# A change to a kernel

A Trainium2 kernel in raw Bass. Each change is traced through the code before it is run; then its result is given, and at the end why.

## The inputs

From the reference program:

~~~python
D_MODEL = 1024
BATCH = 1
SEQ = 256
DEPTH = 2
GRID_W = 64
CTX_LEN = 256
CONV_W = 256
CONV_K = 31
RET_HEADS = 6
RET_DK = 32
RET_DV = 64
RET_W = RET_HEADS * RET_DV
RET_CHUNK = 128
RET_GN_EPS = 1e-5
MLA_HEADS = 6
MLA_Q_RANK = 192
MLA_KV_RANK = 128
MLA_D_NOPE = 64
MLA_D_ROPE = 32
MLA_D_V = 64
MLA_W = MLA_HEADS * MLA_D_V
MLA_SCALE = (MLA_D_NOPE + MLA_D_ROPE) ** -0.5
Q_BLOCK = 128
MIX_W = CONV_W + RET_W + MLA_W
ROPE_DIM = 32
ROPE_PAIRS = ROPE_DIM // 4
ROPE_BASE = 10000.0
N_EXPERTS = 16
N_GROUPS = 4
EXPERTS_PER_GROUP = N_EXPERTS // N_GROUPS
TOP_K = 2
D_EXPERT = 256
EPS = 1e-6
IN_SIZES = (2 * CONV_W, RET_HEADS * RET_DK, RET_HEADS * RET_DK, RET_W, RET_W, RET_W,
            MLA_Q_RANK, MLA_KV_RANK, MLA_D_ROPE)
IN_COLS = 2 * CONV_W + 2 * RET_HEADS * RET_DK + 3 * RET_W + MLA_Q_RANK + MLA_KV_RANK + MLA_D_ROPE
kernel_name = "hymba_conv_retnet_mla_groupmoe_dit"
_drawn_inputs = setup_inputs
def setup_inputs(seed: int = 0) -> dict:
    key = jax.random.key(seed)
    ks = jax.random.split(key, 24)
    f32 = jnp.float32
    def nrm(k, shape, scale):
        return jax.random.normal(k, shape, f32) * scale
    D = D_MODEL
    return {
        "x": nrm(ks[0], (BATCH, SEQ, D), 1.0),
        "c": nrm(ks[1], (BATCH, D), 1.0),
        "ctx": nrm(ks[2], (BATCH, CTX_LEN, D), 1.0),
        "c_ctx": nrm(ks[3], (D,), 1.0),
        "ada_w": nrm(ks[4], (DEPTH, D, 6 * D), 0.5 * D ** -0.5),
        "ada_b": nrm(ks[5], (DEPTH, 6 * D), 0.02),
        "norm1_w": 1.0 + nrm(ks[6], (DEPTH, D), 0.05),
        "norm2_w": 1.0 + nrm(ks[7], (DEPTH, D), 0.05),
        "w_in": nrm(ks[8], (DEPTH, D, IN_COLS), D ** -0.5),
        "conv_dw": nrm(ks[9], (DEPTH, CONV_K, CONV_W), CONV_K ** -0.5),
        "conv_b": nrm(ks[10], (DEPTH, CONV_W), 0.02),
        "conv_ln_w": 1.0 + nrm(ks[11], (DEPTH, CONV_W), 0.05),
        "conv_ln_b": nrm(ks[12], (DEPTH, CONV_W), 0.02),
        "mla_q_norm_w": 1.0 + nrm(ks[13], (DEPTH, MLA_Q_RANK), 0.05),
        "mla_w_uq": nrm(ks[14], (DEPTH, MLA_Q_RANK, MLA_HEADS * (MLA_D_NOPE + MLA_D_ROPE)), MLA_Q_RANK ** -0.5),
        "mla_kv_norm_w": 1.0 + nrm(ks[15], (DEPTH, MLA_KV_RANK), 0.05),
        "mla_w_ukv": nrm(ks[16], (DEPTH, MLA_KV_RANK, MLA_HEADS * (MLA_D_NOPE + MLA_D_V)), MLA_KV_RANK ** -0.5),
        "w_out": nrm(ks[17], (DEPTH, MIX_W, D), MIX_W ** -0.5),
        "router_w": nrm(ks[18], (D, N_EXPERTS), D ** -0.5),
        "router_bias": nrm(ks[19], (N_EXPERTS,), 0.01),
        "moe_w_gate": nrm(ks[20], (DEPTH, N_EXPERTS, D, D_EXPERT), D ** -0.5),
        "moe_w_up": nrm(ks[21], (DEPTH, N_EXPERTS, D, D_EXPERT), D ** -0.5),
        "moe_w_down": nrm(ks[22], (DEPTH, N_EXPERTS, D_EXPERT, D), D_EXPERT ** -0.5),
        "final_norm_w": 1.0 + nrm(ks[23], (D,), 0.05),
    }
def setup_inputs(seed=0):
    import zlib
    import numpy as np
    out = dict(_drawn_inputs(seed))
    spreads = {}
    factors = {'conv_b': 8.0,
     'conv_ln_w': 2.747,
     'conv_ln_b': 5.76,
     'mla_q_norm_w': 8.0,
     'mla_kv_norm_w': 8.0}
    for name, (base, spread) in spreads.items():
        noise = np.random.default_rng([zlib.crc32(name.encode()), seed]).standard_normal(out[name].shape)
        drawn = base * np.exp(spread * noise) if base else spread * noise
        out[name] = __import__('jax').numpy.asarray(drawn.astype(out[name].dtype))
    for name, factor in factors.items():
        out[name] = (out[name] * factor).astype(out[name].dtype)
    return out
~~~

## The kernel

This version passes the check below. Parts that the changes do not touch are left out, as marked.

~~~python
from contextlib import ExitStack
import concourse.bass as bass
from concourse import mybir
P = 128
D = 1024
DEPTH = 2
SEQ = 256
NT = 4
KD = D // P
CONV_W, CONV_K = 256, 31
HEADS, RET_DK, RET_DV = 6, 32, 64
CHUNK_PAD = SEQ + CONV_K - 1
Q_RANK, KV_RANK, D_NOPE, D_ROPE, D_V = 192, 128, 64, 32, 64
# ... lines 14 to 16 left out
N_GROUPS = N_EXPERTS // EPG
EPS, GN_EPS = 1e-6, 1e-5
QKW, VW = 2 * HEADS * RET_DK, HEADS * RET_DV
# ... lines 20 to 22 left out
SLOTS = (N_GROUPS + 1) * GROUP_SLOTS
SLOT_W = D + N_EXPERTS
# ... lines 25 to 30 left out
CONV_U, QK_U, V_U, LAT_U, GF_U, GB_U = range(6)
UNIT_COLS = [(0, 512), (512, QKW), (896, VW), (2048, LATW), (1280, VW), (1664, VW)]
N_WSLOT = 3
SCALE_Q, SHIFT_Q, GATE_Q = 0, 1, 2
MOD_UNITS = [(SHIFT_Q, 0), (SHIFT_Q, 1), (SCALE_Q, 0), (SCALE_Q, 1), (GATE_Q, 0), (GATE_Q, 1)]
def gamma(h):
    return 1.0 - 2.0 ** (-5.0 - h)
# ... lines 38 to 53 left out
        for slot, unit in [(c, ("out", l, c)) for c in range(2)] + \
# ... lines 55 to 63 left out
def build(nc, dram, out):
    units, in_slot, layer_ends, mods = plan()
    unit_at = {u: n for n, u in enumerate(units)}
    mod_at = {m: n for n, m in enumerate(mods)}
    slot_at = {n: (j, ns.index(n)) for j, ns in enumerate(in_slot) for n in ns}
    ada_per_layer = 12
# ... lines 70 to 73 left out
    def before(l, per):
        return sum(per[:l])
    with ExitStack() as ctx:
        def sb(name, shape, dt=F32):
            return ctx.enter_context(nc.sbuf_tensor(name, shape, dt))
        def sem(name):
            return ctx.enter_context(nc.semaphore(name))
        ps = ctx.enter_context(nc.psum_tensor("ps", [P, 8, 512], F32))
        wring = sb("wring", [P, N_WSLOT, 4096])
        x = sb("x", [P, NT, D])
# ... lines 84 to 90 stand in the diff
        v_mla = sb("v_mla", [P, NT, HEADS * D_V])
        o_mla = sb("o_mla", [P, NT, HEADS * D_V])
        stage = sb("stage", [P, 1536])
        tmp = sb("tmp", [P, 768])
        w_uq = sb("w_uq", [P, 2, HEADS * D_QK])
        w_ukv = sb("w_ukv", [P, HEADS * P])
        cqT = sb("cqT", [P, 2, 512])
        ckvT = sb("ckvT", [P, 512])
        sel = sb("sel", [P, 2, P])
        ident = sb("ident", [P, P])
        ones_mean = sb("ones_mean", [P, P])
        rope = sb("rope", [P, 2, 2, D_ROPE])
# ... lines 103 to 121 left out
        tri = sb("tri", [P, P])
# ... lines 123 to 130 left out
        norm_w = work1[:, D:2 * D]
        v_ret = tokens[:, 0:NT * VW].rearrange("p (t n) -> p t n", t=NT)
        gate_act = tokens[:, NT * VW:3 * NT * VW].rearrange("p (f t n) -> p f t n", f=2, t=NT)
# ... lines 134 to 136 left out
        zero_rows = tokens[:, 0:SLOT_W]
        slot_hT = hT_buf[:, :].rearrange("p (b c k n) -> p b c k n", b=2, c=2, k=KD)
# ... lines 139 to 145 stand in the diff
        conv_in = work2[:, 0:2 * 2 * CHUNK_PAD].rearrange("p (c s n) -> p c s n", c=2, s=2)
        conv_sq = work2[:, 0:1024].rearrange("p (c n) -> p c n", c=2)
# ... lines 148 to 153 left out
        qk_tok = stage[:, 0:NT * QKW].rearrange("p (t n) -> p t n", t=NT)
# ... lines 155 to 166 left out
        def unit_view(n):
            kind = units[n][0]
            cols = UNIT_COLS[units[n][2]][1] if kind == "in" else 512
            return wring[:, slot_at[n][0], 0:KD * cols].rearrange("p (k n) -> p k n", k=KD)
        def mod_rows(l, a, u):
            if a == 0:
                held = (v_mla, o_mla)[u // 3][:, :, :].rearrange("p t n -> p (t n)")
                return held[:, u % 3 * 512:u % 3 * 512 + 512]
            if u >= 4:
# ... lines 176 to 181 stand in the diff
        s_small = sem("s_small")
        s_wslot = [sem(f"s_wslot{j}") for j in range(N_WSLOT)]
# ... lines 184 to 191 left out
        s_ada_rows = sem("s_ada_rows")
        s_ada_bc = sem("s_ada_bc")
        s_mod = sem("s_mod")
# ... lines 195 to 201 left out
        s_sig = sem("s_sig")
        s_glu = sem("s_glu")
        s_pad = sem("s_pad")
        s_proj_ps = sem("s_proj_ps")
        s_proj = sem("s_proj")
        s_qk_rope = sem("s_qk_rope")
        s_qkT_ps = sem("s_qkT_ps")
        s_qkT = sem("s_qkT")
# ... lines 210 to 213 left out
        s_latT = sem("s_latT")
# ... lines 215 to 218 left out
        s_csq = sem("s_csq")
        s_cvar_ps = sem("s_cvar_ps")
# ... lines 221 to 226 stand in the diff
        s_retT = sem("s_retT")
        s_retT_ps = sem("s_retT_ps")
# ... lines 229 to 284 left out
        slots = nc.dram_tensor("slots", (SLOTS, SLOT_W), F32, kind="Internal").ap()
        y_slots = nc.dram_tensor("y_slots", (SLOTS, D), F32, kind="Internal").ap()
# ... lines 287 to 293 stand in the diff
            return sum(NORM_TILES[:l]) + (0, 4, 4 + NQ[l])[a] if l < DEPTH else sum(NORM_TILES)
        PROJ_JOBS = [[(u, t) for u in (QK_U, V_U, LAT_U, GF_U, GB_U) for t in range(NT if u < GF_U else NQ[l])]
                     for l in range(DEPTH)]
        per_proj = [len(j) for j in PROJ_JOBS]
        MLA_JOBS = [[("k", h) for h in range(HEADS)] + [("v", t) for t in range(NT)] +
                    [("q", t, half) for t in range(NQ[l]) for half in range(2)] for l in range(DEPTH)]
        per_mla = [len(j) for j in MLA_JOBS]
        ATTN = [[(t, h) for t in range(NQ[l]) for h in range(HEADS)] for l in range(DEPTH)]
# ... lines 302 to 312 left out
        def w_wait(eng, n):
            slot, turn = slot_at[n]
            eng.wait_ge(s_wslot[slot], 16 * (turn + 1))
# ... lines 316 to 327 left out
        def _(sp):
            def load_unit(n):
                u = units[n]
                l = u[1]
                slot, turn = slot_at[n]
                if turn:
                    last = in_slot[slot][turn - 1]
                    if last < layer_ends[0] <= n:
                        sp.wait_ge((s_gu_used, s_gu_used, s_dn_used)[slot], EPG * groups_before(1))
                    else:
                        sp.wait_ge(*freed(last))
                if u[0] == "ada":
                    a, j = u[2], u[3]
                    q, half = MOD_UNITS[j]
# ... lines 342 to 350 left out
                elif u[0] == "in":
                    c0, w = UNIT_COLS[u[2]]
# ... lines 353 to 413 left out
            for l in range(DEPTH):
# ... lines 415 to 427 left out
                for n in range(layer_ends[l - 1] if l else 0, layer_ends[l]):
# ... lines 429 to 433 left out
                    if units[n] == ("ada", l + 1, 0, 1):
                        load_norm_w(l + 1, 0)
# ... lines 436 to 443 stand in the diff
                            (r_bias[:, :], dram["router_bias"].rearrange("(a n) -> a n", a=1).to_broadcast([P, N_EXPERTS])),
                        ):
                            sp.dma_start(dst, src).then_inc(s_const, 16)
                        sp.wait_ge(s_fill, 1)
                        for j in range(SLOTS // P):
                            sp.dma_start(slots[j * P:(j + 1) * P, :], zero_rows).then_inc(s_filled, 16)
# ... lines 450 to 452 left out
            sp.wait_ge(s_mod, len(mods))
            sp.dma_start(norm_w, dram["final_norm_w"].rearrange("(a n) -> a n", a=1).to_broadcast([P, D])).then_inc(s_normw, 16)
            for t in range(2):
                sp.wait_ge(s_final, t + 1)
                sp.dma_start(out[0, t * P:(t + 1) * P, :], h_tok[:, (norm_base(DEPTH, 0) + t) % 2, :]).then_inc(s_out, 16)
# ... lines 458 to 465 stand in the diff
            per = lambda a, b: sum(4 if i < NQ[a] else 2 for i in range(b))
            return sum(per(a, NT) for a in range(l)) + per(l, t)
        @block.tensor
        def _(pe):
            T = nc.tensor
            def modulate(l, a, u):
# ... lines 472 to 474 left out
                if n >= 2:
                    pe.wait_ge(s_ada_rows, n - 1)
                for step in range(2):
                    for strip in range(4):
                        k = 2 * strip + step
                        last = T.matmul(ps[32 * strip:32 * strip + 32, (6 if a and u < 4 else 0) + n % 2, :], c_pad[:, k, :], w[:, k, :],
                                        start=(step == 0), stop=(step == 1),
                                        tile_position=(0, 32 * strip))
                last.then_inc(s_ada_part, 1)
            def broadcast(l, a, u):
                pe.wait_ge(s_ada_rows, ada_at(l, a, u) + 1)
                for s in range(2):
                    if (l, a, u, s) in mod_at:
                        b = mod_at[(l, a, u, s)]
                        if b >= 2:
                            pe.wait_ge(s_mod, b - 1)
# ... lines 491 to 503 left out
            def project_conv(l):
# ... lines 505 to 508 left out
                pe.wait_ge(s_ada_rows, l * ada_per_layer + (6 if l else 4))
                pe.wait_ge(s_mod, mod_at[(l, 0, 4, 0)])
# ... lines 511 to 516 left out
            def project(l, us):
                for i, (u, t) in enumerate(PROJ_JOBS[l]):
# ... lines 519 to 525 left out
                    if i >= 2:
                        pe.wait_ge(s_proj, j - 1)
# ... lines 528 to 531 left out
            def transpose_qk(l):
                for t in range(NT):
                    if t < 2:
                        pe.wait_ge(s_qk_rope, 2 * l + t + 1)
                    else:
                        pe.wait_ge(s_proj, before(l, per_proj) + t + 1)
                        pe.wait_ge(s_qkT, 2 * (NT * l + t - 1))
# ... lines 539 to 543 left out
            def transpose_latents(l):
                pe.wait_ge(s_qkT, 2 * NT * (l + 1))
                for t in range(NT):
                    pe.wait_ge(s_lat_norm, NT * l + t + 1)
                    if t >= 2:
                        pe.wait_ge(s_latT, lat_evacs(l, t - 1))
                    for f, (c0, w) in enumerate(((0, 96), (96, 96), (192, 128), (320, 32))):
                        if f < 2 and t >= NQ[l]:
                            continue
                        last = T.transpose(ps[0:w, 6 + t % 2, f * P:(f + 1) * P], lat_tok[:, t, c0:c0 + w], ident[:, :])
# ... lines 554 to 609 stand in the diff
                for i in range(2):
                    for h in range(HEADS):
                        bank, c0 = RET_BANKS[i][h // 4]
                        c0 += h % 4 * P
                        last = T.transpose(ps[:, bank, c0:c0 + P], retT[:, h, tok(i)], ident[:, :])
                    last.then_inc(s_retT_ps, 1)
            def conv_mean(l):
                for f in range(2):
                    pe.wait_ge(s_mask[f], before(l, per_ret) + HEADS)
# ... lines 619 to 629 left out
            def mla_job(l, i):
                job = MLA_JOBS[l][i]
                j = before(l, per_mla) + i
                bank = 2 + j % 2
# ... lines 634 to 642 left out
                else:
                    _, t, half = job
# ... lines 645 to 664 left out
            def attention(l):
# ... lines 666 to 673 left out
                def scores(i):
                    t, h = items[i]
                    if i >= 2:
                        pe.wait_ge(s_exp, n0 + i - 1)
                    keys = slice(0, 512) if t < 2 else slice(SEQ, 512)
                    T.matmul(ps[:, (n0 + i) % 2, 0:keys.stop - keys.start], qT[:, h, tok(t)], KT[:, h, keys],
                             start=True, stop=True).then_inc(s_score_ps, 1)
# ... lines 681 to 904 left out
            pe.wait_ge(s_cond, 16 * N_COND)
# ... lines 906 to 912 left out
            pe.wait_ge(s_x, 16 * N_X)
            for l in range(DEPTH):
# ... lines 915 to 920 left out
                pe.wait_ge(s_glu, 2 * (l + 1))
                pe.wait_ge(s_sig, 2 * (l + 1))
# ... lines 923 to 928 left out
                for u in (4, 5):
                    modulate(l, 1, u)
# ... lines 931 to 936 stand in the diff
                pe.wait_ge(s_small, 16 * N_SMALL * (l + 1))
                for i in range(10):
# ... lines 939 to 964 left out
        def _(act):
            S = nc.scalar
            steps = [0]
            def chain(ins):
                steps[0] += 1
                ins.then_inc(s_act, 1)
                act.wait_ge(s_act, steps[0])
# ... lines 972 to 983 left out
            def square_sums(l, a, tiles):
                for t in tiles:
# ... lines 986 to 992 left out
                    S.activation(square_junk, x[:, t, :], ACT.Square, accum_out=rstd[:, t:t + 1]).then_inc(s_sumsq, 1)
            def copy_hT(l, a, tiles):
                for t in tiles:
                    i = norm_base(l, a) + t
                    for b in range(2):
# ... lines 998 to 1001 left out
                        S.activation(dst, ps[:, 6 + b, :].rearrange("p (k n) -> p k n", k=4),
                                     ACT.Copy).then_inc(s_hT, 1)
            def project(l, us):
                dst = {QK_U: qk_tok, V_U: v_ret, LAT_U: lat_tok}
                for i, (u, t) in enumerate(PROJ_JOBS[l]):
                    if u not in us:
                        continue
                    j = before(l, per_proj) + i
# ... lines 1010 to 1015 stand in the diff
                    else:
                        S.activation(gate_act[:, u - GF_U, t, :], got, ACT.Silu).then_inc(s_proj, 1)
                    if u == LAT_U:
                        act.wait_ge(s_proj, j + 1)
                        if NT * l + t:
                            act.wait_ge(s_lat_sq, NT * l + t)
                        if t < NQ[l]:
                            chain(S.activation(junk, lat_tok[:, t, 0:Q_RANK], ACT.Square,
# ... lines 1024 to 1026 left out
            def copy_qkT(l):
                for t in range(NT):
# ... lines 1029 to 1031 left out
                    S.activation(qkT[:, f0::2, tok(t)], got[:, f0::2, :], ACT.Copy).then_inc(s_qkT, 1)
                    S.activation(qkT[0:64, f0 + 1::2, tok(t)], got[0:64, f0 + 1::2, :], ACT.Copy).then_inc(s_qkT, 1)
            def copy_latT(l):
                act.wait_ge(s_small, 16 * N_SMALL * (l + 1))
                for t in range(NT):
                    act.wait_ge(s_latT_ps, NT * l + t + 1)
                    bank = 6 + t % 2
                    if t < NQ[l]:
                        for k in range(2):
                            S.activation(cqT[0:96, k, tok(t)], ps[0:96, bank, k * P:(k + 1) * P], ACT.Copy,
                                         scale=q_norm[0:96, k:k + 1]).then_inc(s_latT, 1)
# ... lines 1043 to 1048 stand in the diff
                    act.wait_ge(s_retT_ps, 2 * g + 2)
                    if g:
                        act.wait_ge(s_ret_out, 2 * (g - 1) + i + 1)
                    y = gn_y[:, i, :, :].rearrange("p (f h) n -> p h f n", f=2)
                    for b, (h0, h1) in enumerate(((0, 4), (4, 6))):
                        bank, c0 = RET_BANKS[i][b]
                        S.activation(y[:, h0:h1, :, :],
                                     ps[:, bank, c0:c0 + (h1 - h0) * P].rearrange("p (h f n) -> p h f n", f=2, n=RET_DV),
                                     ACT.Copy).then_inc(s_gn_y, 1)
            def copy_retention(l, s):
                for b in range(3):
                    for f in range(2):
                        act.wait_ge(s_ret_pv[f], before(l, per_ret) + HEADS * s + 2 * (b + 1))
                    S.activation(retT[:, 2 * b:2 * b + 2, :], ps[:, 4 + b, :].rearrange("p (h n) -> p h n", h=2),
                                 ACT.Copy).then_inc(s_retT, 1)
# ... lines 1064 to 1071 left out
            def conv_sq_act(l):
                for c in range(2):
                    act.wait_ge(s_ccent, 2 * l + c + 1)
                    S.activation(conv_sq[:, c, 0:NQ[l] * P], acc[:, c, 0:NQ[l] * P], ACT.Square).then_inc(s_csq, 1)
            def conv_std_act(l):
                act.wait_ge(s_cvar_ps, l + 1)
                S.activation(conv_std[:, 0:NQ[l] * P], ps[:, 1, 0:NQ[l] * P], ACT.Sqrt, bias=eps_col[:, 0:1]).then_inc(s_cstd, 1)
            def conv_out(l):
                for c in range(2):
                    act.wait_ge(s_cnorm, 2 * l + c + 1)
                    S.activation(convT[:, c, 0:NQ[l] * P], acc[:, c, 0:NQ[l] * P], ACT.Silu,
                                 scale=conv_vec[:, c, CONV_K + 1:CONV_K + 2], bias=conv_vec[:, c, CONV_K + 2:CONV_K + 3]).then_inc(s_convT, 1)
            def mla_copy(l, i):
                job = MLA_JOBS[l][i]
                j = before(l, per_mla) + i
                bank = 2 + j % 2
                act.wait_ge(s_mla_ps, j + 1)
                if job[0] == "k":
                    S.activation(KT[0:D_NOPE, job[1], :], ps[0:D_NOPE, bank, :], ACT.Copy).then_inc(s_mla_sb, 1)
                elif job[0] == "v":
                    S.activation(v_mla[:, job[1], :], ps[:, bank, 0:HEADS * D_V], ACT.Copy).then_inc(s_mla_sb, 1)
                else:
                    _, t, half = job
# ... lines 1095 to 1184 left out
            act.wait_ge(s_cond, 16 * N_COND)
            act.wait_ge(s_ones, 1)
            for s in range(2):
                S.activation(c_pad[:, :, s], c_raw[:, s, :], ACT.Silu).then_inc(s_cpad, 1)
            act.wait_ge(s_x, 16 * N_X)
            for l in range(DEPTH):
                square_sums(l, 0, range(NT))
                copy_hT(l, 0, range(NT))
                for j in range(2):
                    act.wait_ge(s_conv_ps, 4 * l + j + 1)
                    S.activation(conv_sig[:, j, 0:NQ[l] * P], ps[:, 2 + j, 0:NQ[l] * P], ACT.Sigmoid).then_inc(s_sig, 1)
                project(l, (QK_U, V_U))
# ... lines 1197 to 1202 stand in the diff
                for i in range(10):
                    mla_copy(l, i)
# ... lines 1205 to 1230 left out
        def _(dve):
            V = nc.vector
            steps = [0]
            def chain(ins):
                steps[0] += 1
                ins.then_inc(s_dve, 1)
                dve.wait_ge(s_dve, steps[0])
            def rows(l, a, u):
# ... lines 1239 to 1241 left out
                V.tensor_tensor(mod_rows(l, a, u), ps[:, (6 if a and u < 4 else 0) + n % 2, :], ada_bias[:, n % 2, :],
                                ALU.add).then_inc(s_ada_rows, 1)
            def bcast(l, a, u):
                q, half = MOD_UNITS[u]
# ... lines 1246 to 1267 left out
            def glu(l):
# ... lines 1269 to 1272 left out
                for c in range(2):
                    V.tensor_tensor(conv_in[:, c, 0:n, CONV_K // 2:CONV_K // 2 + SEQ],
                                    ps[:, c, 0:n * SEQ].rearrange("p (s n) -> p s n", s=n),
                                    conv_sig[:, c, 0:n * SEQ].rearrange("p (s n) -> p s n", s=n),
                                    ALU.mult).then_inc(s_glu, 1)
# ... lines 1278 to 1292 left out
            def rope_qk(l):
                for t in range(2):
                    dve.wait_ge(s_proj, before(l, per_proj) + t + 1)
# ... lines 1296 to 1308 left out
            def taps(l):
                n = NQ[l] // 2
                dve.wait_ge(s_glu, 2 * (l + 1))
                dve.wait_ge(s_small, 16 * N_SMALL * (l + 1))
                for k in range(CONV_K):
                    for c in range(2):
                        i = 2 * (CONV_K * l + k) + c
                        src = conv_in[:, c, 0:n, k:k + SEQ]
                        dst = acc[:, c, 0:n * SEQ].rearrange("p (s n) -> p s n", s=n)
                        if k == 0:
                            V.tensor_scalar(dst, src, dw[:, c, 0:1], conv_vec[:, c, CONV_K:CONV_K + 1], ALU.mult, ALU.add).then_inc(s_taps, 1)
                        else:
                            dve.wait_ge(s_taps, i - 1)
# ... lines 1322 to 1355 stand in the diff
                    dve.wait_ge(s_gn_y, 2 * (g0 + i + 1))
                    chain(V.tensor_reduce(gn_mean[:, i, :], gn_y[:, i, :, :], AX_X, ALU.add))
                    chain(V.tensor_scalar(gn_mean[:, i, :], gn_mean[:, i, :], 1.0 / RET_DV, None, ALU.mult))
                    V.tensor_tensor(gn_y[:, i, :, :], gn_y[:, i, :, :],
                                    gn_mean[:, i, :].rearrange("p (g n) -> p g n", n=1).to_broadcast([P, 12, RET_DV]),
# ... lines 1361 to 1365 left out
                for i in range(2 if stage == 2 else 0):
                    dve.wait_ge(s_gn_rstd, g0 + i + 1)
                    V.tensor_tensor(gn_y[:, i, :, :], gn_y[:, i, :, :],
                                    gn_rstd[:, i, :].rearrange("p (g n) -> p g n", n=1).to_broadcast([P, 12, RET_DV]),
                                    ALU.mult).then_inc(s_gn_norm, 1)
# ... lines 1371 to 1375 left out
            def conv_scale(l):
# ... lines 1377 to 1379 left out
                for c in range(2):
                    V.tensor_tensor(acc[:, c, 0:n], acc[:, c, 0:n], conv_std[:, 0:n], ALU.mult).then_inc(s_cnorm, 1)
# ... lines 1382 to 1431 left out
            def residual(l):
                dve.wait_ge(s_oT_ps, 2 * before(l + 1, NQ))
                for t in range(NQ[l]):
                    for c in range(2):
                        i = 2 * t + c
                        j = 2 * before(l, NQ) + i
                        cols = slice(c * 512, (c + 1) * 512)
# ... lines 1439 to 1446 left out
            def route(l):
                n = NQ[l]
                scr = tmp[:, :]
                at = [0]
# ... lines 1451 to 1506 left out
                rank, over = take([n, N_GROUPS]), take([n, N_GROUPS])
                own = [group_slot[:, j:j + 1, :].to_broadcast([P, n, N_GROUPS]) for j in range(2)]
# ... lines 1509 to 1527 left out
            def experts(l):
# ... lines 1529 to 1567 left out
                if group_passes[l] > N_GROUPS:
                    over = dve.value_load(flags[0:1, 4:5], min_val=0, max_val=1)
                    with dve.If(over > 0):
                        dve.wait_ge(s_over_slot, 32)
                        cols = slot_tok[:, 0, :, D:SLOT_W].rearrange("p c (g e) -> p c e g", g=N_GROUPS)
                        V.tensor_reduce(over_gate, cols, AX_X, ALU.add).then_inc(s_over_gate, 1)
# ... lines 1574 to 1590 left out
            for u in range(4):
                rows(0, 0, u)
# ... lines 1593 to 1595 left out
            dve.wait_ge(s_x, 16 * N_X)
            scale_tiles(0, 0, range(NT))
            for l in range(DEPTH):
# ... lines 1599 to 1604 stand in the diff
                    if l == 0:
                        rows(l, 0, u)
                for u in (4, 5):
# ... lines 1608 to 1613 stand in the diff
                conv_centre(l)
                if RET_PASSES[l] == 2:
# ... lines 1616 to 1637 left out
            for t in range(2):
                i = norm_base(DEPTH, 0) + t
                dve.wait_ge(s_rstd, i + 1)
                V.scalar_tensor_tensor(out=h_tok[:, i % 2, :], in0=x[:, t, :], scalar=rstd[:, t:t + 1],
                                       in1=norm_w, op0=ALU.mult, op1=ALU.mult).then_inc(s_final, 1)
        @block.gpsimd
        def _(pool):
            G = nc.gpsimd
            steps = [0]
            def chain(ins):
                steps[0] += 1
                ins.then_inc(s_pool, 1)
                pool.wait_ge(s_pool, steps[0])
# ... lines 1651 to 1706 left out
            G.memset(ada_bias[:, :, :], 0.0).then_inc(s_bias_zero, 1)
            G.memset(c_pad[:, :, :], 0.0).then_inc(s_ones, 1)
            G.memset(zero_rows, 0.0).then_inc(s_fill, 1)
            for g in range(N_GROUPS):
                G.memset(group_slot[:, 0, g:g + 1], float(g * GROUP_SLOTS))
                G.memset(group_slot[:, 1, g:g + 1], float((N_GROUPS - 1 - g) * GROUP_SLOTS))
            G.memset(ones_mean[:, :], 1.0 / CONV_W)
            G.memset(eps_col[:, :], EPS)
            chain(G.memset(half_neg[:, :], -0.5))
            for l in range(DEPTH):
                norm(l, 0, NT)
# ... lines 1718 to 1723 stand in the diff
                        chain(G.tensor_scalar(lat_rstd[:, t, 0:1], lat_sumsq[:, t, 0:1], 1.0 / Q_RANK, EPS, ALU.mult, ALU.add))
                    chain(G.tensor_scalar(lat_rstd[:, t, 1:2], lat_sumsq[:, t, 1:2], 1.0 / KV_RANK, EPS, ALU.mult, ALU.add))
                    v = lat_rstd[:, t, 0 if t < NQ[l] else 1:2]
                    G.tensor_tensor(v, v, half_neg[:, 0:v.shape[-1]], ALU.pow).then_inc(s_lat_rstd, 1)
                pool.wait_ge(s_latT, lat_evacs(l, NT))
                for h in range(1, HEADS):
                    last = G.tensor_copy(KT[D_NOPE:D_QK, h, :], KT[D_NOPE:D_QK, 0, :])
                last.then_inc(s_kr, 1)
                pool.wait_ge(s_kr, l + 1)
                for s in range(RET_PASSES[l]):
                    g0 = 2 * (before(l, RET_PASSES) + s)
                    for i in range(2):
                        pool.wait_ge(s_gn_var, g0 + i + 1)
                        inverse_root(gn_rstd[:, i, :], RET_DV, GN_EPS).then_inc(s_gn_rstd, 1)
# ... lines 1738 to 1749 left out
def _constants():
    import numpy as np
    ident = np.eye(P, dtype=np.float32)
    sel = np.zeros((P, 2, P), np.float32)
# ... lines 1754 to 1764 stand in the diff
    for i in range(2):
        for g2, pos in enumerate((t[i] // 64, t[i] % 64)):
            ang = pos[:, None] * inv
            for b in range(2):
                cols = slice(16 * g2 + 8 * b, 16 * g2 + 8 * b + 8)
                rope[:, i, 0, cols] = np.cos(ang)
# ... lines 1771 to 1777 stand in the diff
def kernel(**inputs):
    import numpy as np
# ... lines 1780 to 1782 left out
    arrays = {name: np.ascontiguousarray(inputs[name]) for name in _INS}
    cols = np.concatenate([np.asarray(inputs["conv_dw"])] +
# ... lines 1785 to 1788 left out
    dram = {name: nc.dram_tensor(f"in_{name}", a.shape, mybir.dt.from_np(a.dtype), kind="ExternalInput").ap()
# ... lines 1790 to 1794 left out
~~~

## The check

Each version is built for the chip and then run in the instruction-level simulator with its race detector on. The run must end, and the outputs must be finite and agree with the reference within bounds. A version can fail by a data race, a semaphore race, a deadlock, NaN or inf, wrong values, a read of memory that it has not written, or a refusal by the build. The simulator fills memory that was never written with NaN and refuses most reads of bytes that still belong to an earlier tile. The race detector takes semaphore waits and drains, with what follows from them, as order. Queue order serves between TensorE's matmuls and transposes, except in the row-tile case below; on another engine it does not order a compute instruction's write after an earlier compute instruction's read, whatever the distance. It also counts as data races, when nothing orders them, two engines on one PSUM bank and 32-partition quadrant, reads included; two matmuls from different row tiles of one tiling mode into one bank and quadrant; and two Pool instructions in which different Q7 cores both read or both write the same 16 partitions, the cores being counted from each operand's start partition. A wait on an engine's compute instruction covers its earlier compute instructions. Most reads of SBUF or PSUM bytes last written under another tensor's name are refused, padding included.

## Change 1, to the kernel above

~~~diff
--- before.py
+++ after.py
@@ -84,7 +84,9 @@
         hT_buf = sb("hT_buf", [P, 4096])
         mod = sb("mod", [P, 3, 2, D])
         work1 = sb("work1", [P, 4096])
-        decay = sb("decay", [P, 2, HEADS, 384])
+        decay = sb("decay", [P, 2, HEADS, SEQ])
+        q_decay = sb("q_decay", [P, 2, 2, SEQ])
+        k_decay = sb("k_decay", [P, 2, 2, HEADS])
         work2 = sb("work2", [P, 2176])
         convT = sb("convT", [P, 2, 512])
         tokens = sb("tokens", [P, 3 * NT * VW])
@@ -139,7 +141,7 @@
         h_tok = work1[:, 2 * D:4 * D].rearrange("p (b n) -> p b n", b=2)
         conv_sig = h_tok[:, :, 0:512]
         qkT = work1[:, 0:2048].rearrange("p (f n) -> p f n", f=4)
-        masked = [half.rearrange("p (f j n) -> p f j n", f=2, j=4) for half in (work1[:, 2048:4096], hT_buf[:, 2048:4096])]
+        masked = [half.rearrange("p (f j n) -> p f j n", f=2, j=2) for half in (work1[:, 2048:3072], hT_buf[:, 2048:3072])]
         qT = work1[0:D_QK, 0:HEADS * 512].rearrange("p (h n) -> p h n", h=HEADS)
         KT = mod[0:D_QK, 0:2, :, :].rearrange("p a b n -> p (a b n)")[:, 0:HEADS * 512].rearrange(
             "p (h n) -> p h n", h=HEADS)
@@ -176,6 +178,9 @@
                 return gate_rows[:, u - 4, :]
             c0 = u * 512 if u < 3 else 2 * NT * VW
             return tokens[:, c0:c0 + 512]
+        k_state = v_mla[:, 0:2, :].rearrange("p a b -> p (a b)")[:, 0:768].rearrange("p (f j n) -> p f j n", f=2, j=2)
+        state = v_mla[:, 2:4, :].rearrange("p a b -> p (a b)").rearrange("p (h f n) -> p h f n", h=HEADS, f=2)
+        q_state = o_mla[:, :, :].rearrange("p t n -> p (t n)")[:, 512:1536].rearrange("p (a f n) -> p a f n", a=2, f=2)
         s_cond = sem("s_cond")
         s_x = sem("s_x")
         s_const = sem("s_const")
@@ -221,6 +226,11 @@
         s_cstd = sem("s_cstd")
         s_cnorm = sem("s_cnorm")
         s_convT = sem("s_convT")
+        s_k_state = sem("s_k_state")
+        s_q_state = sem("s_q_state")
+        s_state_ps = sem("s_state_ps")
+        s_state = sem("s_state")
+        s_state_zero = sem("s_state_zero")
         s_ret_ps = sem("s_ret_ps")
         s_mask = [sem("s_mask_f"), sem("s_mask_b")]
         s_ret_pv = [sem("s_ret_pv_f"), sem("s_ret_pv_b")]
@@ -287,7 +297,7 @@
         RET_BANKS = [((7, 0), (5, 0)), ((6, 0), (5, SEQ))]
         MODULATE_AT = [(5, 7, 9, 14), (5, 7, 9, 11)]
         NORM_AT = [[(0, 0, 2), (3, 1, 0), (5, 1, 1), (8, 1, 2)], [(1, 0, 0), (3, 0, 1), (6, 0, 2)]]
-        N_COND, N_X, N_CONST = 3, 3, 7
+        N_COND, N_X, N_CONST = 3, 3, 8
         N_SMALL = 5
         NORM_TILES = [4 + NQ[0], 4 + NQ[1]]
         def norm_base(l, a):
@@ -436,8 +446,9 @@
                     if n == 5:
                         for dst, src in (
                             (rope[:, :, :, :], dram["const_rope"]),
-                            (decay[:, 0, :, :], dram["const_decay"][:, 0, :, :]),
-                            (decay[:, 1, :, :], dram["const_decay"][:, 1, :, :]),
+                            (k_decay[:, :, :, :], dram["const_k_decay"]),
+                            (q_decay[:, :, :, :], dram["const_q_decay"]),
+                            (decay[:, :, :, :], dram["const_decay"]),
                             (rank16[:, :], dram["const_rank"]),
                             (tri[:, :], dram["const_tri"]),
                             (router_w[:, :, :], dram["router_w"].rearrange("(p k) n -> p k n", k=KD)),
@@ -458,8 +469,6 @@
             sp.wait_ge(s_out, 32)
         def tok(t):
             return slice(t * P, (t + 1) * P)
-        def key_tile(s, slot):
-            return 2 + slot if slot < 2 else 2 * s + slot - 2
         def in_group(n):
             return tmp[:, 700:700 + 4 * n].rearrange("p (t g) -> p t g", t=n)
         def lat_evacs(l, t):
@@ -554,56 +563,77 @@
                     last.then_inc(s_latT_ps, 1)
             def retention(l, s):
                 r0 = before(l, per_ret) + s * HEADS
+                ahead = 4 if s == 0 else 2
                 def scores(h0):
                     pair = (h0, h0 + 1)
                     for h in pair:
                         r = r0 + h
-                        if s == 0 and h < 2:
-                            pe.wait_ge((s_glu, s_sig)[h], 2 * (l + 1))
+                        if s == 0 and h < 4:
+                            pe.wait_ge(s_glu, 2 * (l + 1))
+                            pe.wait_ge(s_sig, 2 * (l + 1))
                         elif s == 1 and h < 2:
                             pe.wait_ge((s_ccent, s_cstd)[h], (2 * (l + 1), l + 1)[h])
                         else:
-                            pe.wait_ge(s_mask[0], r - 1)
-                            pe.wait_ge(s_mask[1], r - 1)
-                    slots = range(4) if s == 0 else (2, 3)
-                    for slot in slots:
+                            pe.wait_ge(s_mask[0], r + 1 - ahead)
+                            pe.wait_ge(s_mask[1], r + 1 - ahead)
+                    for slot in range(2):
                         for h in pair:
                             q0, side = 32 * (h % 4), h // 4
-                            bank = 2 * (h % 2) + slot // 2 if s == 0 else h % 2
-                            last = T.matmul(ps[:, bank, slot % 2 * SEQ:(slot % 2 + 1) * SEQ],
-                                            qkT[q0:q0 + 32, 2 + side, tok(key_tile(s, slot))],
+                            last = T.matmul(ps[:, h % ahead, slot * SEQ:(slot + 1) * SEQ],
+                                            qkT[q0:q0 + 32, 2 + side, tok(2 * s + slot)],
                                             qkT[q0:q0 + 32, side, s * SEQ:(s + 1) * SEQ], start=True, stop=True,
                                             tile_position=(q0, 0))
-                            if slot == slots[-1]:
+                            if slot == 1:
                                 last.then_inc(s_ret_ps, 1)
                 def sums(h):
                     r = r0 + h
-                    steps = [(j, j) for j in range(2) if s == 0] + [(2, 3), (3, 2)]
-                    for n, js in enumerate(steps):
-                        for f, j in enumerate(js):
-                            if n == 0:
-                                pe.wait_ge(s_mask[f], r + 1)
-                            cols = slice(0, SEQ) if n < len(steps) - 1 else tok(1 - f)
-                            at = h % 2 * SEQ
+                    at = h % 2 * SEQ
+                    for f in range(2):
+                        pe.wait_ge(s_mask[f], r + 1)
+                    if s == 0:
+                        side = h // 4
+                        rows = (P, 64)[side]
+                        for f in range(2):
+                            T.matmul(ps[RET_DV * f:RET_DV * (f + 1), 4 + h // 2, at:at + SEQ],
+                                     state[0:rows, h, f, :], q_state[0:rows, side, f, :],
+                                     start=True, stop=False, tile_position=(0, RET_DV * f))
+                    for n in range(2):
+                        for f in range(2):
+                            j = 1 - n if f else n
+                            cols = tok(1 - f) if n else slice(0, SEQ)
                             last = T.matmul(ps[RET_DV * f:RET_DV * (f + 1), 4 + h // 2, at + cols.start:at + cols.stop],
-                                            v_ret[:, key_tile(s, j), h * RET_DV:(h + 1) * RET_DV], masked[r % 2][:, f, j, cols],
-                                            start=(n == 0), stop=(n == len(steps) - 1), tile_position=(0, RET_DV * f))
-                            if n == len(steps) - 1:
+                                            v_ret[:, 2 * s + j, h * RET_DV:(h + 1) * RET_DV], masked[r % 2][:, f, j, cols],
+                                            start=(s == 1 and n == 0), stop=(n == 1), tile_position=(0, RET_DV * f))
+                            if n == 1:
                                 last.then_inc(s_ret_pv[f], 1)
+                scores(0)
                 if s == 0:
-                    pe.wait_ge(s_ada_rows, l * ada_per_layer + 8)
-                    pe.wait_ge(s_mod, mod_at[(l, 1, 0, 0)])
-                scores(0)
+                    pe.wait_ge(s_state, HEADS * (l + 1))
+                    pe.wait_ge(s_q_state, 2 * (l + 1))
+                    scores(2)
                 if s == 0:
                     pe.wait_ge(s_proj, before(l + 1, per_proj))
                     pe.wait_ge(s_latT, lat_evacs(l, NT))
                 else:
                     pe.wait_ge(s_gn_y, 4 * (before(l, RET_PASSES) + s))
                 for h in range(0, HEADS, 2):
-                    if h + 2 < HEADS:
-                        scores(h + 2)
+                    if h + ahead < HEADS:
+                        scores(h + ahead)
                     sums(h)
                     sums(h + 1)
+            def context_state(l):
+                pe.wait_ge(s_latT, lat_evacs(l, NT))
+                pe.wait_ge(s_proj, before(l, per_proj) + 2 * NT)
+                pe.wait_ge(s_k_state, 2 * (l + 1))
+                for side, heads in enumerate((range(4), range(4, HEADS))):
+                    for f in range(2):
+                        for j in range(2):
+                            for h in heads:
+                                q0 = 32 * (h % 4)
+                                last = T.matmul(ps[q0:q0 + 32, 7, (2 * side + f) * RET_DV:(2 * side + f + 1) * RET_DV],
+                                                k_state[:, f, j, 32 * h:32 * h + 32], v_ret[:, 2 + j, h * RET_DV:(h + 1) * RET_DV],
+                                                start=(j == 0), stop=(j == 1), tile_position=(0, q0))
+                last.then_inc(s_state_ps, 1)
             def turn_retention(l, s):
                 g = before(l, RET_PASSES) + s
                 pe.wait_ge(s_retT, 3 * (g + 1))
@@ -931,6 +961,7 @@
                 project(l, (LAT_U, GF_U, GB_U))
                 transpose_latents(l)
                 pe.wait_ge(s_const, 16 * N_CONST)
+                context_state(l)
                 retention(l, 0)
                 conv_mean(l)
                 turn_retention(l, 0)
@@ -1010,6 +1041,8 @@
                     act.wait_ge(s_proj_ps, j + 1)
                     if l == 0 and u == V_U and t == 0:
                         act.wait_ge(s_filled, 16 * (SLOTS // P + 2))
+                    if u == LAT_U and t == 0:
+                        act.wait_ge(s_k_state, 2 * (l + 1))
                     got = ps[:, 4 + j % 2, 0:UNIT_COLS[u][1]]
                     if u in dst:
                         S.activation(dst[u][:, t, :], got, ACT.Copy).then_inc(s_proj, 1)
@@ -1043,6 +1076,13 @@
                     S.activation(ckvT[:, tok(t)], ps[:, bank, 2 * P:3 * P], ACT.Copy,
                                  scale=kv_norm[:, 0:1]).then_inc(s_latT, 1)
                     S.activation(KT[D_NOPE:D_QK, 0, tok(t)], ps[0:D_ROPE, bank, 3 * P:4 * P], ACT.Copy).then_inc(s_latT, 1)
+            def copy_state(l):
+                act.wait_ge(s_state_ps, l + 1)
+                act.wait_ge(s_state_zero, l + 1)
+                for h in range(HEADS):
+                    own, c0 = slice(32 * (h % 4), 32 * (h % 4) + 32), h // 4 * P
+                    S.activation(state[own, h, :, :], ps[own, 7, c0:c0 + P].rearrange("p (f n) -> p f n", f=2),
+                                 ACT.Copy).then_inc(s_state, 1)
             def groupnorm_in(l, s):
                 g = before(l, RET_PASSES) + s
                 for i in range(2):
@@ -1197,6 +1237,7 @@
                 copy_qkT(l)
                 project(l, (LAT_U, GF_U, GB_U))
                 copy_latT(l)
+                copy_state(l)
                 copy_retention(l, 0)
                 groupnorm_in(l, 0)
                 conv_sq_act(l)
@@ -1322,34 +1363,38 @@
                             V.scalar_tensor_tensor(out=dst, in0=src, scalar=dw[:, c, k:k + 1], in1=dst,
                                                    op0=ALU.mult, op1=ALU.add).then_inc(s_taps, 1)
             def masks(l, s):
-                k = RET_DK ** -0.5
+                ahead = 4 if s == 0 else 2
                 for h in range(HEADS):
                     r = before(l, per_ret) + s * HEADS + h
                     dve.wait_ge(s_ret_ps, r + 1)
-                    far = [gamma(h) ** P, gamma(HEADS - 1 - h) ** P]
-                    def own(slot):
-                        bank = 2 * (h % 2) + slot // 2 if s == 0 else h % 2
-                        return ps[:, bank, slot % 2 * SEQ:(slot % 2 + 1) * SEQ]
-                    def decayed(f, slot, cols, t0, scale):
+                    def decayed(f, slot, cols, t0):
                         n = cols.stop - cols.start
-                        return V.scalar_tensor_tensor(out=masked[r % 2][:, f, slot, cols], in0=own(slot)[:, cols],
-                                                      scalar=float(scale * k), in1=decay[:, f, h, t0:t0 + n],
+                        c0 = slot * SEQ + cols.start
+                        return V.scalar_tensor_tensor(out=masked[r % 2][:, f, slot, cols], in0=ps[:, h % ahead, c0:c0 + n],
+                                                      scalar=float(RET_DK ** -0.5), in1=decay[:, f, h, t0:t0 + n],
                                                       op0=ALU.mult, op1=ALU.mult)
                     whole = slice(0, SEQ)
                     if r >= 2:
                         dve.wait_ge(s_ret_pv[0], r - 1)
-                    if s == 0:
-                        decayed(0, 0, whole, P, far[0])
-                        decayed(0, 1, whole, P, 1.0)
-                    decayed(0, 2, whole, 0, 1.0)
-                    decayed(0, 3, slice(P, SEQ), 0, 1.0).then_inc(s_mask[0], 1)
+                    decayed(0, 0, whole, 0)
+                    decayed(0, 1, slice(P, SEQ), 0).then_inc(s_mask[0], 1)
                     if r >= 2:
                         dve.wait_ge(s_ret_pv[1], r - 1)
-                    if s == 0:
-                        decayed(1, 0, whole, 0, 1.0)
-                        decayed(1, 1, whole, 0, far[1])
-                    decayed(1, 3, whole, P, 1.0)
-                    decayed(1, 2, slice(0, P), SEQ, 1.0).then_inc(s_mask[1], 1)
+                    decayed(1, 1, whole, 0)
+                    decayed(1, 0, slice(0, P), P).then_inc(s_mask[1], 1)
+            def keys_for_state(l):
+                dve.wait_ge(s_proj, before(l, per_proj) + NT)
+                for f in range(2):
+                    V.tensor_tensor(k_state[:, f, :, :].rearrange("p j (h n) -> p j h n", h=HEADS),
+                                    qk_tok[:, 2:4, VW // 2:VW].rearrange("p j (h n) -> p j h n", h=HEADS),
+                                    k_decay[:, f, :, :].rearrange("p j (h n) -> p j h n", n=1).to_broadcast([P, 2, HEADS, RET_DK]),
+                                    ALU.mult).then_inc(s_k_state, 1)
+            def queries_for_state(l):
+                dve.wait_ge(s_qkT, 2 * NT * (l + 1))
+                for side, n in ((0, P), (1, 64)):
+                    V.tensor_tensor(q_state[0:n, side, :, :],
+                                    qkT[0:n, side, 0:SEQ].rearrange("p (f n) -> p f n", f=1).to_broadcast([n, 2, SEQ]),
+                                    q_decay[0:n, side, :, :], ALU.mult).then_inc(s_q_state, 1)
             def groupnorm(l, s, stage):
                 g0 = 2 * (before(l, RET_PASSES) + s)
                 for i in range(2 if stage == 0 else 0):
@@ -1599,6 +1644,7 @@
                 glu(l)
                 dve.wait_ge(s_const, 16 * N_CONST)
                 rope_qk(l)
+                keys_for_state(l)
                 if l:
                     dve.wait_ge(s_x2, before(l, NQ))
                 for u in (4, 5):
@@ -1608,6 +1654,7 @@
                     bcast(l, 0, u)
                 for u in (4, 5):
                     rows(l, 1, u)
+                queries_for_state(l)
                 norm_latents(l)
                 taps(l)
                 masks(l, 0)
@@ -1718,6 +1765,8 @@
                 for e0 in (0, CONV_K // 2 + SEQ):
                     last = G.memset(conv_in[:, :, :, e0:e0 + CONV_K // 2], 0.0)
                 last.then_inc(s_pad, 1)
+                pool.wait_ge(s_mod, mod_at[(l, 0, 4, 0)])
+                G.memset(state, 0.0).then_inc(s_state_zero, 1)
                 for t in range(NT):
                     pool.wait_ge(s_lat_sq, NT * l + t + 1)
                     if t < NQ[l]:
@@ -1754,11 +1803,20 @@
     for s in range(2):
         sel[s::32, s, :] = 1.0
     p = np.arange(P)[:, None, None].astype(np.float64)
-    n = np.arange(384)[None, None, :]
+    n = np.arange(SEQ)[None, None, :]
     g = gamma(np.arange(HEADS, dtype=np.float64))[None, :, None]
-    fwd, bwd = n - p, p + SEQ - n
+    fwd, bwd = n - p, p + P - n
     decay = np.stack([np.where(fwd >= 0, g ** np.maximum(fwd, 0), 0.0),
                       np.where(bwd >= 0, g[:, ::-1] ** np.maximum(bwd, 0), 0.0)], axis=1).astype(np.float32)
+    heads = np.arange(HEADS, dtype=np.float64)
+    j = np.arange(SEQ).reshape(2, P).T[:, :, None].astype(np.float64)
+    k_decay = np.stack([gamma(heads) ** (SEQ - j), gamma(heads[::-1]) ** j], axis=1) * RET_DK ** -0.5
+    q_decay = np.zeros((P, 2, 2, SEQ))
+    i = np.arange(SEQ, dtype=np.float64)
+    for h in range(HEADS):
+        rows = slice(32 * (h % 4), 32 * (h % 4) + 32)
+        q_decay[rows, h // 4, 0] = gamma(h) ** i
+        q_decay[rows, h // 4, 1] = gamma(HEADS - 1 - h) ** (SEQ - i)
     t = np.arange(SEQ).reshape(2, P)
     inv = 10000.0 ** (-np.arange(8, dtype=np.float64) / 8)
     rope = np.zeros((P, 2, 2, D_ROPE), np.float32)
@@ -1771,7 +1829,9 @@
                 rope[:, i, 1, cols] = np.sin(ang) * (1 if b else -1)
     rank = np.broadcast_to(np.arange(N_EXPERTS, 0, -1, dtype=np.float32), (P, N_EXPERTS)).copy()
     tri = np.triu(np.ones((P, P), np.float32), 1) / CONV_W
-    return {"const_ident": ident, "const_tri": tri, "const_sel": sel, "const_decay": decay, "const_rope": rope, "const_rank": rank}
+    return {"const_ident": ident, "const_tri": tri, "const_sel": sel, "const_decay": decay,
+            "const_k_decay": k_decay.astype(np.float32), "const_q_decay": q_decay.astype(np.float32),
+            "const_rope": rope, "const_rank": rank}
 _INS = ["x", "c", "ctx", "c_ctx", "ada_w", "ada_b", "norm1_w", "norm2_w", "w_in",
         "mla_w_uq", "mla_kv_norm_w", "mla_w_ukv", "w_out", "router_w", "router_bias", "moe_w_gate",
         "moe_w_up", "moe_w_down", "final_norm_w"]
~~~

### Trace

1. Hunks in order.
- `decay` shrinks to [P,2,6,256]; new `q_decay`, `k_decay`.
- `masked` shrinks to two slots per direction.
- New views: `k_state` (`v_mla` flat 0:768), `state` (`v_mla` flat 768:1536), `q_state` (`o_mla` flat 512:1536).
- Five new semaphores; `N_CONST` 7 to 8 with eight `s_const` DMAs; `key_tile` removed.
- PE `retention`: pass 0 scores in banks `h % 4`, state matmuls open the groups in banks 4 to 6; the waits `s_ada_rows >= 12l+8` and `s_mod >= mod_at[(l,1,0,0)]` are removed.
- PE `context_state` into bank 7, ACT `copy_state` out of it; ACT waits `s_k_state` before LAT_U tile 0.
- DVE `masks`, `keys_for_state`, `queries_for_state`; Pool memset of `state`; host tables.

2. Counts and space. The DMA list holds rope, k_decay, q_decay, decay, rank16, tri, router_w, r_bias: eight, equal to `N_CONST`. Per partition, `decay` loses 2·6·128·4 = 6144 bytes and the new tables add 4096 + 96, so SBUF use falls by 1952 bytes.

3. Aliasing with `mod_rows(l, 0, u)`. Units 0, 1, 2 are `v_mla` 0:512, 512:1024, 1024:1536. Units 3, 4, 5 are `o_mla` 0:512, 512:1024, 1024:1536. So `k_state` covers units 0 and 1, `state` covers units 1 and 2, and `q_state` covers units 4 and 5. PE `broadcast` reads these rows.
- Does the Pool memset of `state` follow those reads? It waits `s_mod >= mod_at[(l,0,4,0)]`, the number of broadcasts listed before unit 4. `plan()` is left out; by the same wait in `project_conv` this covers units 0 to 3. Each `s_mod` increment is DVE's evacuation of a finished broadcast matmul, so the memset follows the reads.
- `keys_for_state` waits `s_proj >= base + 4`. The QK projections come after `project_conv` on PE, which waited on that same `s_mod` count. The write to `k_state` is ordered through PE and ACT.
- `queries_for_state` writes units 4 and 5. On DVE it follows `bcast(l, 0, u)` for u in (4, 5), whose wait on the broadcast matmuls is in left-out lines 1246 to 1267. For l = 0, `rows(0,0,4..5)` wrote those bytes on DVE, and PE read them after `s_ada_rows`, which chains to that wait.

4. `qk_tok` and `lat_tok`. `keys_for_state` reads `qk_tok[:, 2:4, 192:384]`, written by ACT jobs 2 and 3, covered by `s_proj >= base + 4`. The definition of `lat_tok` is left out. If it shares `stage`, ACT's new wait `s_k_state >= 2(l+1)` precedes the first LAT_U copy. Can that wait deadlock? DVE reaches `keys_for_state` after `rope_qk`, which needs `s_proj` up to base+2, then base+4; ACT issues both earlier in `project(l, (QK_U, V_U))`. No cycle forms.

5. `context_state`, bank 7. Readers before it are the `copy_latT` reads of banks 6 and 7, covered by `s_latT >= lat_evacs(l, NT)`. V tiles 2 and 3 are jobs 6 and 7, covered by `s_proj >= base + 8`. All matmuls use K = 128, row tile 0, column tiles q0 = 0, 32, 64, 96.
- Groups: side 0, f 0 uses columns 0:64; f 1 uses 64:128; side 1 uses 128:192 and 192:256 on quadrants 0 and 1 only.
- The Trainium skill, PSUM — Partial Sum Buffer, says a `first_mm` clears the bits over the bank and the written quadrants, leaving data. In each quadrant, j = 0 (start) and j = 1 finish before the next group starts, so no open group loses its bits.

6. `copy_state`. h = 0 reads `ps[0:32, 7, 0:128]`, h = 3 reads `ps[96:128, 7, 0:128]`, h = 4 reads `ps[0:32, 7, 128:256]`, h = 5 reads `ps[32:64, 7, 128:256]`: all written in step 5. It waits `s_state_ps` and `s_state_zero`. The next PE write to bank 7, in `turn_retention`, follows `pe.wait_ge(s_state, 6(l+1))`. Does PE write another bank-7 quadrant meanwhile? `scores(0)` uses banks 0 and 1 only.

7. Removed waits. On PE, `modulate(l, 1, u)` for u = 4, 5 writes bank `n % 2`, that is banks 0 and 1, and DVE `rows(l, 1, u)` reads them. `scores(0)` writes `ps[:, 0]` and `ps[:, 1]` and now comes before `pe.wait_ge(s_q_state, ...)`. Is it ordered after those DVE reads?
- The removed count 12l+8 depends on `ada_at`, left out. Its position before `scores(0)` fits a guard on these reads.
- Other paths: `transpose_latents` waits `s_lat_norm >= 4l+t+1`. DVE runs `norm_latents(l)` after `rows(l, 1, 4..5)`, and a wait on an engine's compute instruction covers its earlier compute instructions. The increment of `s_lat_norm` is left out, but `norm_latents` is the DVE step after `s_lat_rstd`. PE passes that wait before `context_state` and `retention`, so the reads, and the earlier `bcast(l, 0, u)` reads, are covered.
- The same wait covers `queries_for_state`, which also precedes `norm_latents`.

8. Score banks, l = 0, r0 = 0. h = 0..3 write banks 0..3 from row tiles 0, 32, 64, 96: one bank each. Banks 2 and 3 held `conv_sig` sources, covered by `s_sig >= 2`. h = 4 writes bank 0 after `s_mask >= 1`; h = 5 writes bank 1 from row 32 after `s_mask >= 2`. DVE mask h = 1 needs `s_ret_ps >= 2` and no `s_ret_pv`, so `scores(4)` before `sums(0)` completes. Mask r = 2 waits `s_ret_pv >= 1`, given by `sums(0)`. `s_ret_ps` increments in head order within each pair. Do banks 2 and 3 collide with later `mla_job` writes? Their last reader is mask h = 3, covered by `sums(3)`'s wait. Pass 1 has ahead 2 and waits `r - 1` as before.

9. `sums`, s = 0. Head 0 uses bank 4, columns 0:256; f 0 is partitions 0:64, f 1 is 64:128, each opened with start=True. Head 1 opens columns 256:512 after head 0 closes. Heads 4 and 5 use K = 64 rows at tile (0, 64f), then K = 128 matmuls accumulate into bank 6. The row position is 0 in both; the tiling mode differs, so the rule on different row tiles of one mode does not name this pair. `q_state[0:64, 1]` is written by `queries_for_state` with n = 64, from `qkT[0:64, 1]`, which `copy_qkT` writes. Off-head rows of `state` are zero from the memset, so foreign queries drop out.
- Later `mla_copy` writes into `v_mla` follow ACT's `copy_retention` waits on `s_ret_pv`, which cover PE's reads of `state`, `k_state` and `q_state`.

10. Values. Old forward, context slot 0: γ^128·γ^(128+i−p) = γ^(256−p+i). New: γ^(256−j)·γ^i with j = p, equal. Slot 1, j = 128+p: old γ^(128+i−p), new γ^(128−p+i), equal. Backward slot 0: old γ'^(p+256−i), new γ'^p·γ'^(256−i). Slot 1: old γ'^(p+384−i), new γ'^(128+p+256−i). Both match, with the scale in `k_decay`.
- Own keys, backward slot 1: old exponent p+256−(128+i), new p+128−i. Slot 0: old p−i, new p+128−(128+i). `sums` reads f 1 as j = 1 whole, then j = 0 on `tok(0)`, matching what `masks` writes.

11. Operands. `keys_for_state` and `queries_for_state` use 4-D SBUF patterns from partition 0. ACT copies start at 0, 32, 64 or 96 with 32 partitions on both sides. Pool's memset touches SBUF only; its neighbours write `conv_in` and `lat_rstd` from partition 0, the same core mapping.

12. Weighing. No certain fault appears. The riskiest access is `scores(0)` into banks 0 and 1 without the removed waits, closed by `pe.wait_ge(s_lat_norm, NT * l + t + 1)`. Next is the `q_state` overwrite of units 4 and 5, resting on left-out `bcast` waits. A data race in left-out aliasing is the remaining possibility; the forecast is a pass.

Verdict before the run: it passes the check (chance of passing: 66 in 100).

### Result

The version passed the check.

## Why change 1 passed

A near version failed with a data race:

~~~text
PsumBankConflict: PSUM bank conflict (core 0): PE WRITE(ps) and the earlier PE WRITE(ps) both use PSUM bank 4, partitions 0-31, and nothing orders them: the earlier instruction is PE instruction #369 and engine PE is only synchronized with PE instructions through #360. PSUM collision: two Tensor Engine matmuls from different row tiles (stationary operands at SBUF partitions 0 and 32, tiling mode 32x64) write the same PSUM bank quadrant (partitions 0-63 and 0-63) without ordering. The PE array runs different row tiles of one tiling mode concurrently; on trn2 this is NRT error 1004 (PSUM_COLLISION) at 4 or more fp32 columns per matmul and silently wrong sums at 1-2 columns.
[cut]
~~~

From that version to this one (the hunks that bear on the fault; one other is left out):

~~~diff
--- before.py
+++ after.py
@@ -180,5 +180,5 @@
             return tokens[:, c0:c0 + 512]
         k_state = v_mla[:, 0:2, :].rearrange("p a b -> p (a b)")[:, 0:768].rearrange("p (f j n) -> p f j n", f=2, j=2)
-        state = v_mla[:, 2, 0:4 * RET_DV].rearrange("p (a f n) -> p a f n", a=2, f=2)
+        state = v_mla[:, 2:4, :].rearrange("p a b -> p (a b)").rearrange("p (h f n) -> p h f n", h=HEADS, f=2)
         q_state = o_mla[:, :, :].rearrange("p t n -> p (t n)")[:, 512:1536].rearrange("p (a f n) -> p a f n", a=2, f=2)
         s_cond = sem("s_cond")
@@ -591,9 +592,10 @@
                         pe.wait_ge(s_mask[f], r + 1)
                     if s == 0:
-                        q0, side = 32 * (h % 4), h // 4
+                        side = h // 4
+                        rows = (P, 64)[side]
                         for f in range(2):
                             T.matmul(ps[RET_DV * f:RET_DV * (f + 1), 4 + h // 2, at:at + SEQ],
-                                     state[q0:q0 + 32, side, f, :], q_state[q0:q0 + 32, side, f, :],
-                                     start=True, stop=False, tile_position=(q0, RET_DV * f))
+                                     state[0:rows, h, f, :], q_state[0:rows, side, f, :],
+                                     start=True, stop=False, tile_position=(0, RET_DV * f))
                     for n in range(2):
                         for f in range(2):
@@ -607,5 +609,5 @@
                 scores(0)
                 if s == 0:
-                    pe.wait_ge(s_state, 2 * (l + 1))
+                    pe.wait_ge(s_state, HEADS * (l + 1))
                     pe.wait_ge(s_q_state, 2 * (l + 1))
                     scores(2)
@@ -1077,7 +1079,8 @@
             def copy_state(l):
                 act.wait_ge(s_state_ps, l + 1)
-                for side, n in ((0, P), (1, 64)):
-                    S.activation(state[0:n, side, :, :],
-                                 ps[0:n, 7, side * P:(side + 1) * P].rearrange("p (f n) -> p f n", f=2),
+                act.wait_ge(s_state_zero, l + 1)
+                for h in range(HEADS):
+                    own, c0 = slice(32 * (h % 4), 32 * (h % 4) + 32), h // 4 * P
+                    S.activation(state[own, h, :, :], ps[own, 7, c0:c0 + P].rearrange("p (f n) -> p f n", f=2),
                                  ACT.Copy).then_inc(s_state, 1)
             def groupnorm_in(l, s):
@@ -1763,4 +1766,6 @@
                     last = G.memset(conv_in[:, :, :, e0:e0 + CONV_K // 2], 0.0)
                 last.then_inc(s_pad, 1)
+                pool.wait_ge(s_mod, mod_at[(l, 0, 4, 0)])
+                G.memset(state, 0.0).then_inc(s_state_zero, 1)
                 for t in range(NT):
                     pool.wait_ge(s_lat_sq, NT * l + t + 1)
~~~

The most fragile place is the state matmul that opens each group of pass 0 in `sums`. Heads 0 and 1 both write bank `4 + h // 2` = 4, on the same partitions. In the near version the operands were `state[q0:q0 + 32, side, f, :]` with `tile_position=(q0, RET_DV * f)`. Head 0 then ran from row tile 0 and head 1 from row tile 32, in mode 32x64. That matches the message: stationary partitions 0 and 32, output partitions 0-63, which in bank 4 are the state matmuls of `sums(0)` and `sums(1)` with f = 0. The `s_mask` waits ahead of head 1 depend on score matmuls, not on head 0's state matmul.

The rule is in the message and in the Trainium skill, PSUM — Partial Sum Buffer: different row tiles of one tiling mode writing one bank and quadrant collide unless synchronised, and disjoint columns do not help.

This version uses `state[0:rows, h, f, :]` with `tile_position=(0, RET_DV * f)`, so every such matmul sits at row 0 and queue order serves. The wider contraction needs zeros in the other heads' rows. `G.memset(state, 0.0)` supplies them, `act.wait_ge(s_state_zero, l + 1)` orders it before `copy_state`, which writes `state[own, h, :, :]`, and PE waits `s_state >= HEADS * (l + 1)`, six copies per layer. The score matmuls keep `tile_position=(q0, 0)`, but each pair writes two different banks. Behaviour on a chip: not run.

The trace in hindsight. The forecast was right. Step 9 decided it: row position 0 for every matmul into banks 4 to 6, with zeroed off-head rows of `state`. Step 12 ranked the removed waits as the riskiest place rather than this one. Step 11 is false in one detail: `queries_for_state` uses 3-D patterns of shape [n, 2, SEQ], and only `keys_for_state` uses 4-D ones; this does not bear on the result. Steps 3, 4 and 7 rested on left-out lines: `plan()`, the waits in `bcast`, the definition of `lat_tok`, `ada_at` and the increment of `s_lat_norm`. The pass settles those doubts for the checker, along with the 64-row then 128-row accumulation into bank 6; on a chip these are not run.

To carry over. When a change adds matmuls with `tile_position=(q0, …)` for 32-row operands, list bank, quadrant and row tile for each consecutive head and check that no two row tiles of one tiling mode share a bank and quadrant without a wait or an explicit drain. If the operand is widened to start at row 0 instead, check who zeroes the extra rows and which wait orders that.
